# A change to a kernel

A Trainium2 kernel in raw Bass. Each change is traced through the code before it is run; then its result is given, and at the end why.

## The inputs

From the reference program:

~~~python
D_MODEL = 1024
BATCH = 1
SEQ = 256
DEPTH = 2
CONV_WIDTH = D_MODEL // 2
CONV_HEADS = 8
CONV_K = 3
POOL_WIDTH = D_MODEL // 2
POOL_WINDOWS = (2, 4, 8, 16)
POOL_GROUPS = len(POOL_WINDOWS)
POOL_GROUP_DIM = POOL_WIDTH // POOL_GROUPS
MIX_WIDTH = CONV_WIDTH + POOL_WIDTH
IN_COLS = 4 * CONV_WIDTH + 2 * POOL_WIDTH
NORM_EPS = 1e-6
N_MIXERS = 4
HEAD_DIM = 64
Q_BLOCK = 128
D_FF = 2816
EPS = 1e-6
NEG = -1e30
FORCE = 1e9
NSA_HQ = 16
NSA_HKV = 4
CMP_BLOCK = 32
CMP_STRIDE = 16
CMP_HIDDEN = 256
SEL_BLOCK = 64
SEL_TOPK = 16
NSA_WINDOW = 512
NSA_IN = NSA_HQ * HEAD_DIM + 6 * NSA_HKV * HEAD_DIM + 3 * NSA_HQ
DIFF_H = 8
DIFF_IN = 3 * DIFF_H * 2 * HEAD_DIM
GDN_H = 8
GDN_DK = 128
GDN_DV = 128
GDN_CONV = 4
GDN_CHUNK = 64
GDN_QKV = GDN_H * (2 * GDN_DK + GDN_DV)
GDN_IN = GDN_QKV + 2 * GDN_H + GDN_H * GDN_DV
SWA_HQ = 16
SWA_HKV = 4
SWA_WINDOW = 128
SWA_IN = (SWA_HQ + 2 * SWA_HKV) * HEAD_DIM
f32 = jnp.float32
_drawn_inputs = setup_inputs
def setup_inputs(seed=0):
    out = dict(first_inputs(seed))
    for name, value in second_inputs(seed + 1).items():
        if name != "x":
            out[name + "_2"] = value
    return out
def setup_inputs(seed=0):
    import zlib
    import numpy as np
    out = dict(_drawn_inputs(seed))
    spreads = {}
    factors = {'g_post': 2.785,
     'ffn1_norm_2': 5.364,
     'mix_norm_2': 3.338,
     'ffn2_norm_2': 6.351,
     'nsa_q_norm_2': 8.0,
     'nsa_k_norm_2': 8.0,
     'nsa_cmp_pos_2': 8.0,
     'diff_q_norm_2': 5.885,
     'diff_k_norm_2': 7.162,
     'diff_subln_2': 7.621}
    for name, (base, spread) in spreads.items():
        noise = np.random.default_rng([zlib.crc32(name.encode()), seed]).standard_normal(out[name].shape)
        drawn = base * np.exp(spread * noise) if base else spread * noise
        out[name] = __import__('jax').numpy.asarray(drawn.astype(out[name].dtype))
    for name, factor in factors.items():
        out[name] = (out[name] * factor).astype(out[name].dtype)
    return out
~~~

## The kernel

This version passes the check below. Parts that the changes do not touch are left out, as marked.

~~~python
import math
from contextlib import ExitStack
import concourse.bass as bass
from concourse import mybir
from concourse.alu_op_type import AluOpType as ALU
F32 = mybir.dt.float32
F32R = mybir.dt.float32r
I32 = mybir.dt.int32
ACT = mybir.ActivationFunctionType
AX = mybir.AxisListType
P = 128
T = 256
TT = T // P
D = 1024
KD = D // P
# ... lines 16 to 20 left out
DFF = 2816
NPAIR = DFF // 256
# ... lines 23 to 34 left out
SPL = 3
# ... lines 36 to 43 left out
OUT1_ORDER = [2, 3, 0, 1]
# ... lines 45 to 47 left out
CONV_NSA, CONV_NSA_O, CONV_DIFF, CONV_DIFF_O = 3, 4, 7, 8
OUT_BLK, OUT_NSA, OUT_DIFF = (0, 1), 3, 6
OUT_FFN = {0: 2, 1: 4, 2: 5, 3: 7}
class Tally:
    def __init__(self, sem):
        self.sem, self.n, self.it, self.per = sem, 0, None, 0
# ... lines 54 to 57 left out
    def value(self, n):
        return n if self.it is None else n + self.it * self.per
def stream_items():
# ... lines 61 to 68 left out
    for c in OUT1_ORDER:
        items.append(("w", "out1", 0, c))
        if c != OUT1_ORDER[0]:
# ... lines 72 to 78 left out
    items += [("w", "out1", 1, c) for c in OUT1_ORDER]
    def ffn(q):
        got = []
        for j in range(NPAIR):
# ... lines 83 to 85 left out
        return got + [("w", "fout", q, NPAIR - 1)]
# ... lines 87 to 89 left out
    items += [("w", "nsao", c) for c in range(4)]
    items += ffn(1) + ffn(2)
    items += [("w", "diff", c) for c in range(12)]
    items += [("w", "diffo", c) for c in range(4)]
    items += ffn(3)
    return items
def two_blocks_kernel(nc, a, out):
    ctx = ExitStack()
    with ctx:
# ... lines 99 to 102 left out
        x = sb("x", [P, TT, D])
        xn = sb("xn", [P, TT, D])
# ... lines 105 to 111 left out
        sT_hi = sb("sT_hi", [P, KD, T], F32R)
        sT_lo = sb("sT_lo", [P, KD, T], F32R)
# ... lines 114 to 116 left out
        bias_c = sb("bias_c", [P, TT, HQ, NCMP])
        dist = sb("dist", [P, T])
        dist_c = sb("dist_c", [P, TT, NCMP])
# ... lines 120 to 161 left out
        cmp_hi, cmp_lo = (v.rearrange("p k t -> p (k t)")[:, 0:1920]
                          .rearrange("p (k m n) -> p k m n", k=2, m=CMP_TILES) for v in (sT_hi, sT_lo))
        cmp_flat = [v.rearrange("p k t -> p (k t)") for v in (sT_hi, sT_lo)]
# ... lines 165 to 172 left out
        gates = sb("gates", [P, TT, NGATE])
# ... lines 174 to 179 left out
        wtmp = proj[:, TT * NSA_IN:TT * NSA_IN + 512]
        whi_f, hT_hi_f, sT_hi_f, cmp_hi_f = (v.bitcast(F32) for v in (whi[:, :, :], hT_hi[:, :, :], sT_hi[:, :, :], cmp_hi))
        acc = ctx.enter_context(nc.psum_tensor("acc", [P, 8, 512], F32))
# ... lines 183 to 192 left out
        chunk_used = sem("chunk_used")
# ... lines 194 to 197 left out
        mod_ps = sem("mod_ps")
        diag_ready = sem("diag_ready")
        gate_ps = sem("gate_ps")
        gate_sb = sem("gate_sb")
        x_ready = sem("x_ready")
        ss_ready = sem("ss_ready")
# ... lines 204 to 206 left out
        feat_ready = sem("feat_ready")
# ... lines 208 to 211 left out
        y_ps = sem("y_ps")
# ... lines 213 to 215 left out
        dve_step = sem("dve_step")
# ... lines 217 to 250 left out
        w_raw = [r for r, it in enumerate(items) if it[0] == "w"]
        w_at = {items[r][1:]: w for w, r in enumerate(w_raw)}
# ... lines 253 to 259 left out
        def source(item):
            if item[0] == "ada":
                return col_chunk(a["w_ada"][item[1]], item[2] * CC)
            kind, *at = item[1:]
            if kind == "in1":
                return col_chunk(a["w_in"][at[0]], at[1] * CC)
            if kind == "out1":
                return row_chunk(a["w_out"][at[0]], at[1])
            if kind == "fin":
                return col_chunk(ffn_in[at[0]], at[2] * DFF + at[1] * CC)
            if kind == "fout":
                return row_chunk(ffn_out[at[0]], at[1])
            if kind == "nsa":
                return col_chunk(a["nsa_w_in_2"][0], at[0] * CC, NGATE if at[0] == 10 else CC)
            if kind == "cmp":
                return a["nsa_cmp_w1_2"][0, at[0]].rearrange("(k p) n -> p k n", p=P)[:, at[1] * 8:at[1] * 8 + 8, :]
            if kind == "nsao":
                return row_chunk(a["nsa_w_out_2"][0], at[0])
            if kind == "diff":
# ... lines 279 to 285 left out
        out_last = [w_at[k] for k in (("out1", 0, 1), ("out1", 1, 1), ("fout", 0, 10), ("nsao", 3), ("fout", 1, 10),
                                      ("fout", 2, 10), ("diffo", 3), ("fout", 3, 10))]
        def bank_complete(eng, o, k):
            if k < 3:
                eng.wait_ge(y_ps, 3 * o + k + 1)
            else:
                eng.wait_ge(chunk_used, out_last[o] + 1)
        def pair_at(j):
            return 3 * j - 1 if j else 0
        def landed_value(r, it=0):
# ... lines 296 to 298 left out
        def _(sp):
# ... lines 300 to 323 left out
            while r < len(items):
                if items[r][1] == "fin":
                    ffn_loads(items[r][2], r)
                    r += 3 * NPAIR
# ... lines 328 to 332 left out
            for tt in range(TT):
                sp.wait_ge(x_ready, 2 * 7 + tt + 1)
                sp.dma_start(out[0].rearrange("(t p) n -> p t n", p=P)[:, tt], x[:, tt, :]).then_inc(out_stored, 16)
            sp.wait_ge(out_stored, 16 * TT)
        @block.gpsimd
        def _(pool):
# ... lines 339 to 375 left out
            step(nc.gpsimd.iota(dist_c[:, :, :], pattern=[[P, TT], [-16, NCMP]], base=-31, channel_multiplier=1,
                                allow_small_or_imprecise_dtypes=True))
            def pooling(l):
                p0 = pf[:, 16:20, :]
                src, dst = p0, pool_a
                for g, d in enumerate((1, 2, 4, 8)):
                    step(nc.gpsimd.tensor_copy(dst[:, g:4, 0:d], src[:, g:4, 0:d]))
                    step(nc.gpsimd.tensor_tensor(dst[:, g:4, d:T], src[:, g:4, d:T], src[:, g:4, 0:T - d], ALU.add))
                    src, dst = dst, (pool_b if dst is pool_a else pool_a)
                for g, w in enumerate(WINDOWS):
# ... lines 386 to 405 left out
            pool.wait_ge(x_ready, 4)
            for h in range(HQ):
# ... lines 408 to 412 left out
                step(nc.gpsimd.affine_select(out=bias_c[:, :, h, :], in_=bias_c[:, :, h, :], compare_op=ALU.is_ge,
                                             fill=NEG, base=-31, pattern=[[P, TT], [-16, NCMP]],
# ... lines 415 to 427 left out
            nc.gpsimd.affine_select(out=dist_c[:, :, :], in_=dist_c[:, :, :], compare_op=ALU.is_ge, fill=0.0,
                                    base=-31, pattern=[[P, TT], [-16, NCMP]],
                                    channel_multiplier=1).then_inc(bias_ready, 1)
        nsa_steps = [(b, hkv, tt) for b in ("sel", "win") for hkv in range(HKV) for tt in range(TT)]
        nsa_steps += [("cmp", half, tt) for half in range(2) for tt in range(TT)]
        diff_steps = [("diff", hp, tt) for hp in range(DIFF_H // 2) for tt in range(TT)]
        NS = len(nsa_steps)
        att_steps = nsa_steps + diff_steps
        NA = len(att_steps)
        pj = proj[:, 0:TT * NSA_IN].rearrange("p (t n) -> p t n", t=TT)
        vblk = pj[0:8 * NCMP, :, 1024:1536]
        pd = proj[:, :].rearrange("p (t n) -> p t n", t=TT)
# ... lines 440 to 443 left out
        def _(act):
# ... lines 445 to 449 left out
            def split_hi(w, it=0, n=CH):
                r = w_raw[w]
                act.wait_ge(raw_landed[r % RAW], landed_value(r, it))
                if w >= SPL:
                    act.wait_ge(chunk_used, it * 6 + (w - SPL + 1))
                nc.scalar.activation(whi[:, w % SPL, 0:n], raw[:, r % RAW, 0:n], ACT.Copy).then_inc(hi_ready, 1)
            def split_to(w):
# ... lines 457 to 464 stand in the diff
                    act.sem_inc(ss_ready, 1)
            def to_features(f, dst, scale=None, shift=None):
                for kt in range(KD):
                    if kt % 2 == 0:
                        act.wait_ge(turned, 4 * f + kt // 2 + 1)
                    src = acc[:, kt // 2, (kt % 2) * T:(kt % 2) * T + T]
                    if shift is not None:
                        nc.scalar.activation(h1[:, kt, :], src, ACT.Identity, bias=shift(kt), scale=scale(kt))\
                          .then_inc(feat_hi, 1)
                    elif scale is not None:
# ... lines 475 to 477 left out
            def ffn(q):
                w0 = w_at[("fin", q, 0, 0)]
                def silu_pair(j, it=0):
                    act.wait_ge(chunk_used, it * 6 + (w0 + pair_at(j) + 1))
                    act.wait_ge(gated, it * 2 + (NPAIR * q + j))
                    nc.scalar.activation(silu_a[:, j % 2, :], acc[:, (2 * j) % 4, :], ACT.Silu).then_inc(silu_ready, 1)
                for j in range(2):
                    split_to(w0 + pair_at(j) + LEAD)
                    silu_pair(j)
                split_to(w0 + 4 + LEAD)
# ... lines 488 to 493 left out
                split_to(w0 + 29 + LEAD)
                silu_pair(10)
                split_to(w0 + 31 + LEAD)
            def evict(n, w, dst, func=ACT.Copy, width=None):
                act.wait_ge(chunk_used, w + 1)
                src = acc[:, n % 4, :]
                if width is not None:
                    src = src.rearrange("p (t n) -> p t n", t=TT)[:, :, 0:width]
                nc.scalar.activation(dst, src, func).then_inc(proj_ready, 1)
            act.wait_ge(c_ps, 1)
            nc.scalar.activation(cact[:, :], acc[:, 7, 0:KD], ACT.Silu).then_inc(cact_ready, 1)
            nc.scalar.activation(lam_s[:, 7:8], acc[:, 7, 0:1], ACT.Copy).then_inc(silu_ready, 1)
            for l in range(2):
                if l == 0:
                    act.wait_ge(x_landed, 16)
                    for tt in range(TT):
# ... lines 510 to 517 stand in the diff
                for n, c in enumerate(IN1_ORDER):
                    w = w_at[("in1", l, c)]
                    split_to(w + LEAD)
                    func = ACT.Silu if c in (6, 7, 10, 11) else ACT.Copy
                    evict(n, w, proj[:, c * 512:(c + 1) * 512], func)
                act.wait_ge(gate_ps, l + 1)
                nc.scalar.activation(gate_row[:, :], acc[:, 4:6, :].rearrange("p b n -> p (b n)"), ACT.Copy)\
                  .then_inc(gate_sb, 1)
                for c in OUT1_ORDER[:3]:
                    split_to(w_at[("out1", l, c)] + LEAD)
                for tt in range(TT):
                    bank_complete(act, l, 2 * tt + 1)
                    step(nc.scalar.activation(scratch[:, tt * D:(tt + 1) * D],
# ... lines 531 to 540 stand in the diff
            def turn_out(n, dst, gain, who):
                for b in range(n):
                    yield b
            def attention(first, last):
                for i in range(first, last + 4):
                    if i >= first + 4 and att_steps[i - 4][0] == "diff":
                        j = i - 4
# ... lines 548 to 554 left out
                        if j >= NA - TT:
# ... lines 556 to 558 left out
                    if first + 2 <= i < last + 2:
# ... lines 560 to 562 left out
                        if j >= first + 2:
                            act.wait_ge(pv_ps, j - 1)
                        if s[0] == "cmp":
                            nc.scalar.activation(pT[0:8 * NCMP, j % 2, 0:P], acc[0:8 * NCMP, 4, 0:P], ACT.Copy)\
                              .then_inc(pT_act, 1)
                        else:
                            n = (4 if s[0] != "diff" else 2) * nk(s)
# ... lines 570 to 575 stand in the diff
                        b = i % 3
                        if s[0] == "cmp":
                            nc.scalar.activation(sc[:, b, 0:8 * NCMP], sc[:, b, 0:8 * NCMP], ACT.Exp)\
                              .then_inc(probs, 1)
                        else:
                            for m in range(4):
                                v = sc[:, b, m * nk(s):(m + 1) * nk(s)]
                                ins = nc.scalar.activation(v, v, ACT.Exp, bias=nmax[:, b, m:m + 1],
# ... lines 584 to 590 stand in the diff
                split_to(w + LEAD)
                if n in (8, 9):
                    tt = n - 8
                    act.wait_ge(proj_ready, 24 + 8)
                    act.wait_ge(cmpr_ready, 2)
                    if tt:
                        act.wait_ge(sq_free, 1)
# ... lines 598 to 601 left out
                if c in (4, 5):
                    act.wait_ge(chunk_used, w + 1)
                    for tt in range(TT):
# ... lines 605 to 620 left out
            split_to(w_at[("cmp", 0, 0)] + LEAD)
# ... lines 622 to 624 left out
            for kv in range(2):
                for half in range(2):
                    split_to(w_at[("cmp", kv, half)] + LEAD)
            for kv in range(2):
                act.wait_ge(chunk_used, w_at[("cmp", kv, 1)] + 1)
# ... lines 630 to 652 left out
            for e in range(2):
                half = slice(e * DH, (e + 1) * DH)
                nc.scalar.activation(kblk[half, :, e * NCMP:(e + 1) * NCMP],
                                     acc[half, 4, P:P + HKV * NCMP].rearrange("p (h n) -> p h n", h=HKV), ACT.Copy,
                                     scale=colB[half, B_NK:B_NK + 1]).then_inc(cmp_sb, 1)
            attention(0, NS)
            to_features(CONV_NSA_O, sT_hi)
            for c in range(3):
# ... lines 661 to 667 stand in the diff
                split_to(min(w + LEAD, w_at[("diff", 11)]))
                if n in (8, 9):
                    tt = n - 8
                    act.wait_ge(proj_ready, 35 + 8)
                    if tt:
                        act.wait_ge(sq_free, 2 + tt)
                    nc.scalar.activation(scratch[:, 0:2 * D], pd[:, tt, 0:2 * D], ACT.Square).then_inc(qsq_ready, 1)
# ... lines 675 to 683 left out
            attention(NS, NA)
            to_features(CONV_DIFF_O, sT_hi, scale=lambda kt: gsub[:, 0:1])
            for c in range(3):
                split_to(w_at[("diffo", c)] + LEAD)
            ffn_all(3)
        @block.vector
        def _(dve):
# ... lines 691 to 719 left out
            def stream_to(w):
                end = w_raw[min(w, NW - 1)] + 1
                while raw_at[0] < end:
                    r = raw_at[0]
                    if items[r][0] == "ada":
                        accumulate_ada(r, items[r][1], items[r][2])
                    else:
                        split_lo(r, size(items[r]), w_raw.index(r))
                    raw_at[0] += 1
# ... lines 729 to 740 left out
            def normalise(n_ss, tiles=range(TT)):
                for tt in tiles:
                    dve.wait_ge(ss_ready, n_ss + tt + 1)
                    rsqrt(rs[:, tt:tt + 1], stat[:, tt:tt + 1], 1, 1.0 / D)
                    nc.vector.tensor_scalar(xn[:, tt, :], x[:, tt, :], rs[:, tt:tt + 1], None, ALU.mult)\
                      .then_inc(xn_ready, 1)
            def to_features(f, dst_hi, dst_lo, scale=None):
                for kt in range(KD):
                    if kt % 2 == 0:
                        dve.wait_ge(feat_hi, 8 * f + kt + 2)
                    src = acc[:, kt // 2, (kt % 2) * T:(kt % 2) * T + T]
                    if scale is not None:
                        nc.vector.scalar_tensor_tensor(out=dst_lo[:, kt, :], in0=src, scalar=scale(kt),
                                                       in1=dst_hi[:, kt, :], op0=ALU.mult, op1=ALU.subtract)\
                          .then_inc(feat_ready, 1)
# ... lines 756 to 762 stand in the diff
                        xv = x[:, tt, nh * 512:(nh + 1) * 512]
                        ins = nc.vector.scalar_tensor_tensor(out=xv, in0=acc[:, 4 + 2 * tt + nh, :], scalar=factor,
                                                             in1=xv, op0=ALU.mult, op1=ALU.add)
# ... lines 766 to 772 stand in the diff
                    dve.wait_ge(silu_ready, it * 2 + (NPAIR * q + j + 2))
                    dve.wait_ge(chunk_used, it * 6 + (w0 + pair_at(j) + 2))
                    dve.wait_ge(s_ready, it * 2 + (8 + NPAIR * q + j))
                    nc.vector.tensor_tensor(sact[:, :], silu_a[:, j % 2, :], acc[:, (2 * j + 1) % 4, :],
                                            ALU.mult).then_inc(gated, 1)
                    dve.wait_ge(gated, it * 2 + (NPAIR * q + j + 2))
                    at = slice(2 * (j % 2), 2 * (j % 2) + 2)
                    sv = sact.rearrange("p (k t) -> p k t", t=T)
                    step(nc.vector.tensor_copy(sT_hi[:, at, :], sv))
                    nc.vector.tensor_tensor(sT_lo[:, at, :], sv, sT_hi_f[:, at, :], ALU.subtract).then_inc(s_ready, 1)
                for j in range(2):
                    stream_to(w0 + pair_at(j) + 1 + LEAD)
                    gate_pair(j)
                stream_to(w0 + 4 + LEAD)
# ... lines 787 to 796 left out
                stream_to(w0 + 30 + LEAD)
                gate_pair(10)
                stream_to(w0 + 31 + LEAD)
# ... lines 800 to 805 left out
            normalise(0, [0])
            ada_chunks(1)
            normalise(0, [1])
# ... lines 809 to 814 left out
            def modulation(l, part):
                dve.wait_ge(mod_ps, 2 * l + part + 1)
                if part == 0:
                    step(nc.vector.tensor_tensor(mod[:, 0:16], acc[:, 6 if l == 0 else 0, 0:16], colB[:, 24 * l:24 * l + 16], ALU.add))
                    step(nc.vector.tensor_copy(shift1[:, l, :], mod[:, 0:8]))
                    step(nc.vector.scalar_tensor_tensor(out=gain1[:, l, :], in0=mod[:, 8:16], scalar=1.0,
                                                        in1=colA[:, A_GPRE + 8 * l:A_GPRE + 8 * l + 8], op0=ALU.add,
                                                        op1=ALU.mult))
                    dve.sem_inc(diag_ready, 1)
                else:
                    step(nc.vector.tensor_tensor(mod[:, 16:24], acc[:, 4, 16:24],
                                                 colB[:, 24 * l + 16:24 * l + 24], ALU.add))
                    step(nc.vector.tensor_tensor(gate_col[:, :], mod[:, 16:24],
                                                 colA[:, A_GPOST + 8 * l:A_GPOST + 8 * l + 8], ALU.mult))
                    for kt in range(KD):
                        ins = nc.vector.tensor_scalar(diag[:, kt * P:(kt + 1) * P], ident[:, :],
                                                      gate_col[:, kt:kt + 1], None, ALU.mult)
                        step(ins)
                    dve.sem_inc(diag_ready, 2)
            def y_split(k0, n):
                for k in range(k0, k0 + n, 2):
                    step(nc.vector.tensor_copy(sT_hi[:, k:k + 2, :], y1[:, k:k + 2, :]))
                    nc.vector.tensor_tensor(sT_lo[:, k:k + 2, :], y1[:, k:k + 2, :], sT_hi_f[:, k:k + 2, :],
                                            ALU.subtract).then_inc(s_ready, 1)
            n_ss = 0
            x_updates = 0
            n_proj = 0
            for l in range(2):
                if l == 0:
# ... lines 844 to 852 stand in the diff
                    nc.vector.tensor_tensor(hT_lo[:, kt, :], h1[:, kt, :], hT_hi_f[:, kt, :], ALU.subtract)\
                      .then_inc(feat_ready, 1)
                for n, c in enumerate(IN1_ORDER):
                    stream_to(w_at[("in1", l, c)] + LEAD)
                    if n == 0 and l == 0:
                        dve.wait_ge(consts_ready, 1)
                        step(nc.vector.reciprocal(pos1[:, :], pos1[:, :]))
                        for g, w in enumerate(WINDOWS):
# ... lines 861 to 879 left out
                    if n == 6:
                        modulation(l, 1)
# ... lines 882 to 886 left out
                    dve.wait_ge(proj_ready, n_proj + 11 + hf)
                    step(nc.vector.tensor_tensor(y1[:, 2 * hf:2 * hf + 2, :], v1[:, 2 * hf:2 * hf + 2, :],
                                                 pf[:, 4 + 2 * hf:6 + 2 * hf, :], ALU.mult))
                    y_split(2 * hf, 2)
                n_proj += 12
                for c in OUT1_ORDER[:3]:
# ... lines 893 to 916 stand in the diff
                O = acc[:, 6 + j % 2, :]
                if s[0] == "cmp":
                    half, tt = s[1:]
                    step(nc.vector.reciprocal(rw[:, 0:8], psums[:, j % 4, 0:8]))
                    step(nc.vector.tensor_tensor(
                        rw[:, 0:8], rw[:, 0:8],
# ... lines 923 to 931 left out
                tt, nh, h0 = s[2], 4, 4 * s[1]
                ps = psums[:, j % 4, 0:nh]
                gv = gates[:, tt, 3 * h0:3 * (h0 + nh)].rearrange("p (h e b) -> p e h b", e=2, b=3)[:, :, :, br]
                step(nc.vector.reciprocal(rw[:, 0:nh], ps))
                rv = rw[:, 0:nh].rearrange("p (e h) -> p e h", e=2)
                step(nc.vector.tensor_tensor(rv, rv, gv, ALU.mult))
                ov = xn[:, tt, h0 * DH:(h0 + nh) * DH].rearrange("p (h e d) -> p e h d", e=2, d=DH)
# ... lines 939 to 945 left out
                else:
                    step(ins)
                    nc.vector.tensor_tensor(ov, ov, wtmp[:, 0:nh * DH].rearrange("p (e h d) -> p e h d", e=2, d=DH),
                                            ALU.add).then_inc(combined, 1)
                dve.wait_ge(combined, j + 1)
            def attention(first, last):
                for i in range(first, last + (4 if first == 0 else 1)):
                    if i >= first + 4 and first == 0:
                        combine(i - 4)
                    if i < last:
# ... lines 956 to 988 left out
                    if first < i <= last:
# ... lines 990 to 999 left out
                        elif s[0] == "diff":
# ... lines 1001 to 1005 left out
                                                                scalar=lam_s[:, 5:6], in1=ps[:, 0:2], op0=ALU.mult,
                                                                op1=ALU.mult))
                            for h in range(2):
                                ins = nc.vector.scalar_tensor_tensor(out=pv[:, h, :], in0=pv[:, 2 + h, :],
                                                                     scalar=ps[:, 8 + h:9 + h], in1=pv[:, h, :],
                                                                     op0=ALU.mult, op1=ALU.add)
# ... lines 1012 to 1019 stand in the diff
                if n == 4:
                    for kv in range(2):
                        for hb in range(2):
                            dve.wait_ge(kc_ps, 2 * kv + hb + 1)
                            step(nc.vector.tensor_copy(
                                kcT[DH:P, kv, 2 * hb:2 * hb + 2, 0:T - 1],
# ... lines 1026 to 1047 left out
                if n == 10:
                    for tt in range(TT):
# ... lines 1050 to 1059 left out
            stream_to(w_at[("cmp", 0, 0)] + LEAD)
# ... lines 1061 to 1064 left out
            stream_to(w_at[("cmp", 0, 1)] + LEAD)
            stream_to(w_at[("cmp", 1, 0)] + LEAD)
            stream_to(w_at[("cmp", 1, 1)] + LEAD)
# ... lines 1068 to 1089 left out
                    acc[0:8 * NCMP, 7, f * DH:(f + 1) * DH].unsqueeze(1).to_broadcast(shape),
                    vmask[:, :].unsqueeze(2).to_broadcast(shape), ALU.mult).then_inc(vblk_ready, 1)
            dve.wait_ge(bias_ready, 1)
            attention(0, NS)
            for tt in range(TT):
                dve.sem_inc(xn_ready, 1)
# ... lines 1096 to 1107 stand in the diff
                stream_to(w_at[("diff", min(n + LEAD, 11))])
                if n in (8, 9):
                    tt = n - 8
                    dve.wait_ge(qsq_ready, 4 + tt + 1)
                    step(nc.vector.tensor_reduce(out=stat[:, 32 * tt:32 * tt + 32],
                                                 in_=scratch[:, 0:2 * D].rearrange("p (g d) -> p g d", d=DH),
                                                 axis=AX.X, op=ALU.add))
# ... lines 1115 to 1117 left out
                for tt in range(TT if n == 10 else 0):
# ... lines 1119 to 1121 left out
            for b in (5, 7, 1, 3):
                dve.wait_ge(qk_turned, 8 + DIFF_BANKS.index(b) + 1)
                dst = (qT if b < 4 else kT)[:, 2 * (b % 4):2 * (b % 4) + 2, :]
                gcol = gq[:, 1:2] if b < 4 else colB[:, B_DK:B_DK + 1]
                nc.vector.tensor_scalar(dst, acc[:, b, :].rearrange("p (h t) -> p h t", h=2), gcol, None,
                                        ALU.mult).then_inc(qk_dve, 1)
            dve.wait_ge(gexp_ready, 3)
# ... lines 1129 to 1134 stand in the diff
                                             in_=scratch[:, tt * D:(tt + 1) * D].rearrange("p (g d) -> p g d", d=P),
                                             axis=AX.X, op=ALU.add))
                rsqrt(rs[:, 8 * tt:8 * tt + 8], stat[:, 8 * tt:8 * tt + 8], 8, 1.0 / P)
                ov = xn[:, tt, :].rearrange("p (h d) -> p h d", d=P)
                ro = rs[:, 8 * tt:8 * tt + 8].unsqueeze(2).to_broadcast([P, DIFF_H, P])
                nc.vector.tensor_tensor(ov, ov, ro, ALU.mult).then_inc(xn_ready, 1)
# ... lines 1141 to 1147 stand in the diff
            def turn(f):
                for tt in range(TT):
                    pe.wait_ge(xn_ready, 2 * f + tt + 1)
                    for kt in range(KD):
                        ins = nc.tensor.transpose(acc[:, kt // 2, (kt % 2) * T + tt * P:(kt % 2) * T + tt * P + P],
                                                  xn[:, tt, kt * P:(kt + 1) * P], ident[:, :])
                        if tt == 1 and kt % 2 == 1:
                            ins.then_inc(turned, 1)
            def chunk_ready(w, it=0):
                pe.wait_ge(raw_done, it * 6 + (w_raw[w] + 1))
            def cols_by_tokens(w, bank, it=0, first=None):
                s = w % SPL
                hi = whi[:, s, :].rearrange("p (k n) -> p k n", k=8)
                lo = wlo[:, s, :].rearrange("p (k n) -> p k n", k=8)
                for ft in range(2):
                    o = acc[:, bank, ft * T:(ft + 1) * T]
                    cs = slice(ft * P, (ft + 1) * P)
                    for kt in range(KD):
                        if first is not None and ft == 0 and kt % 2 == 0:
                            pe.wait_ge(feat_ready, 8 * first + kt + 2)
                        nc.tensor.matmul(o, hi[:, kt, cs], hT_hi[:, kt, :], start=kt == 0, stop=False)
                        nc.tensor.matmul(o, hi[:, kt, cs], hT_lo[:, kt, :], start=False, stop=False)
                        ins = nc.tensor.matmul(o, lo[:, kt, cs], hT_hi[:, kt, :], start=False, stop=kt == KD - 1)
                ins.then_inc(chunk_used, 1)
            def tokens_by_cols(w, bank, n=CC, first=None):
                s = w % SPL
                hi = whi[:, s, 0:8 * n].rearrange("p (k n) -> p k n", k=8)
                lo = wlo[:, s, 0:8 * n].rearrange("p (k n) -> p k n", k=8)
                for tt in range(TT):
                    o = acc[:, bank, tt * T:tt * T + n]
                    ts = slice(tt * P, (tt + 1) * P)
                    for kt in range(KD):
                        if first is not None and tt == 0 and kt % 2 == 0:
                            pe.wait_ge(feat_ready, 8 * first + kt + 2)
                        nc.tensor.matmul(o, hT_hi[:, kt, ts], hi[:, kt, :], start=kt == 0, stop=False)
# ... lines 1183 to 1205 stand in the diff
            pe.wait_ge(params_landed, 16 * N_PARAMS)
            nc.tensor.transpose(acc[:, 4, 0:A_N], rowsA[0:A_N, :], ident[0:A_N, 0:A_N])
            nc.tensor.transpose(acc[:, 5, 0:B_N], rowsB[0:B_N, :], ident[0:B_N, 0:B_N]).then_inc(cols_ready, 1)
            def sum_modulation(l, part):
                pe.wait_ge(ada_ready, 2 * l + part)
                b = 4 if part else 0
                for j in (range(0, 16) if part == 0 else range(16, 24)):
# ... lines 1213 to 1216 left out
                pe.wait_ge(raw_done, r + 1)
                for j in (2 * r, 2 * r + 1):
                    ins = nc.tensor.matmul(acc[:, 6, j:j + 1], acc_ada[:, j * P:(j + 1) * P], ones[:, 0:1],
                                           start=True, stop=True)
                if r == 4:
                    turn(0)
            ins.then_inc(mod_ps, 1)
            n_s = n_proj = 0
            for l in range(2):
                if l:
                    turn(l)
                for n, c in enumerate(IN1_ORDER):
                    w = w_at[("in1", l, c)]
                    chunk_ready(w)
                    if n >= 4:
                        pe.wait_ge(proj_ready, n_proj + n - 3)
                    cols_by_tokens(w, n % 4, first=l if n == 0 else None)
                    if n == 6:
                        pe.wait_ge(wsmall_landed, 48)
# ... lines 1236 to 1241 left out
                        sum_modulation(l, 1)
                    if n == 10:
                        pe.wait_ge(diag_ready, 3 * (l + 1) if l == 0 else 6)
                        for nh in range(2):
                            ins = nc.tensor.matmul(acc[:, 4 + nh, :], ones[:, :], diag[:, nh * 512:(nh + 1) * 512],
                                                   start=True, stop=True)
# ... lines 1248 to 1258 stand in the diff
            def ffn(q, n_s):
                f = CONV_FFN[q]
                turn(f)
                w0 = w_at[("fin", q, 0, 0)]
                def in_chunk(j, half, it=0):
                    w = w0 + pair_at(j) + half
# ... lines 1265 to 1275 stand in the diff
                    if j:
                        down(0)
                with pe.Fori(0, 4) as it:
                    for j in (2, 3):
                        in_chunk(j, 0, it)
                        in_chunk(j, 1, it)
# ... lines 1282 to 1289 stand in the diff
                n = nk(s)
                if s[0] == "cmp":
                    pe.wait_ge(cmp_sb, 3)
                    for p4 in range(4):
                        pair = 4 * s[1] + p4
                        ins = nc.tensor.matmul(acc[:, b, p4 * 2 * n:(p4 + 1) * 2 * n],
# ... lines 1296 to 1351 left out
            def attention(first, last):
                n_mixed = 0 if first == 0 else 4
                for i in range(first, last + 3):
                    if i < last:
# ... lines 1356 to 1358 left out
                    if first + 2 <= i < last + 2:
# ... lines 1360 to 1375 left out
            n_s += NPAIR
            turn(CONV_NSA)
            for n, c in enumerate(NSA_ORDER):
                w = w_at[("nsa", c)]
                chunk_ready(w)
# ... lines 1381 to 1383 left out
                if n == 3:
                    for kv in range(2):
                        pe.wait_ge(proj_ready, n_proj + kv + 1)
                        for h in range(HKV):
                            for tt in range(TT):
# ... lines 1389 to 1396 left out
            for kv in range(2):
                for half in range(2):
                    w = w_at[("cmp", kv, half)]
                    chunk_ready(w)
                    hi = whi[:, w % SPL, :].rearrange("p (k n) -> p k n", k=8)
                    lo = wlo[:, w % SPL, :].rearrange("p (k n) -> p k n", k=8)
                    o = acc[:, 4 + kv, 0:CMP_HIDDEN]
                    for k in range(8):
# ... lines 1405 to 1407 left out
                        nc.tensor.matmul(o, bh, hi[:, k, :], start=m == 0, stop=False)
                        nc.tensor.matmul(o, bh, lo[:, k, :], start=False, stop=False)
                        ins = nc.tensor.matmul(o, bl, hi[:, k, :], start=False, stop=m == 15)
                    ins.then_inc(chunk_used, 1)
# ... lines 1412 to 1416 left out
            for pair in range(8):
                for tt in range(TT):
# ... lines 1419 to 1421 left out
            def turn_keys(b):
                for h in range(HKV):
# ... lines 1424 to 1426 left out
                    for tt in range(TT):
# ... lines 1428 to 1450 left out
                                       stop=True)
            ins.then_inc(vsel_ps, 1)
            pe.wait_ge(kcn_ready, 2)
            nc.tensor.transpose(acc[:, 4, P:P + rows], kcn.rearrange("p c d -> p (c d)"), ident[0:rows, 0:rows])\
              .then_inc(kcn_ps, 1)
            pe.wait_ge(qk_act, 4)
# ... lines 1457 to 1467 stand in the diff
            n_s += NPAIR
            turn(CONV_DIFF)
            for n in range(12):
                w = w_at[("diff", n)]
                chunk_ready(w)
                if n >= 4:
# ... lines 1474 to 1477 left out
            for bank in DIFF_BANKS:
                if bank < 4:
                    pe.wait_ge(proj_ready, n_proj - 3 + bank)
                for pair in (2 * bank, 2 * bank + 1):
                    for tt in range(TT):
                        ins = turn_heads(pd[:, tt, pair * P:(pair + 1) * P], bank, pair, tt)
                ins.then_inc(qk_turned, 1)
            pe.wait_ge(qk_act, 8)
# ... lines 1486 to 1496 stand in the diff
         "ffn1_norm_2", "ffn1_w_in_2", "ffn1_w_out_2", "mix_norm_2", "ffn2_norm_2", "ffn2_w_in_2", "ffn2_w_out_2",
         "nsa_w_in_2", "nsa_w_out_2", "nsa_q_norm_2", "nsa_k_norm_2", "nsa_cmp_pos_2", "nsa_cmp_w1_2",
         "nsa_cmp_w2_2", "diff_w_in_2", "diff_w_out_2", "diff_q_norm_2", "diff_k_norm_2", "diff_lambda_2",
         "diff_subln_2"]
def kernel(**inputs):
    import numpy as _np
# ... lines 1503 to 1507 left out
    for name in _USED:
        arr = _np.ascontiguousarray(inputs[name])
        arrays[f"in_{name}_dram"] = arr
        args[name] = nc.dram_tensor(f"in_{name}_dram", arr.shape, _mybir.dt.from_np(arr.dtype),
                                    kind="ExternalInput").ap()
    out = nc.dram_tensor("out_dram", (1, T, D), F32, kind="ExternalOutput").ap()
# ... lines 1514 to 1516 left out
~~~

## The check

Each version is built for the chip and then run in the instruction-level simulator with its race detector on. The run must end, and the outputs must be finite and agree with the reference within bounds. A version can fail by a data race, a semaphore race, a deadlock, NaN or inf, wrong values, a read of memory that it has not written, or a refusal by the build. The simulator fills memory that was never written with NaN and refuses most reads of bytes that still belong to an earlier tile.

## Change 1, to the kernel above

~~~diff
--- before.py
+++ after.py
@@ -457,8 +457,8 @@
                 while split_at[0] <= min(w, NW - 1):
                     split_hi(split_at[0], n=size(items[w_raw[split_at[0]]]))
                     split_at[0] += 1
-            def sumsq(n_x, n_ss):
-                for tt in range(TT):
+            def sumsq(n_x, tiles=range(TT)):
+                for tt in tiles:
                     act.wait_ge(x_ready, 2 * n_x + tt + 1)
                     step(nc.scalar.activation(scratch[:, tt * D:(tt + 1) * D], x[:, tt, :], ACT.Square,
                                               accum_out=stat[:, tt:tt + 1]))
@@ -510,8 +510,6 @@
                         step(nc.scalar.activation(scratch[:, tt * D:(tt + 1) * D], x[:, tt, :], ACT.Square,
                                                   accum_out=stat[:, tt:tt + 1]))
                         act.sem_inc(ss_ready, 1)
-                else:
-                    sumsq(1 - 1, None)
                 split_to(w_at[("in1", l, IN1_ORDER[0])])
                 act.wait_ge(diag_ready, 1 if l == 0 else 4)
                 to_features(l, hT_hi, scale=lambda kt: gain1[:, l, kt:kt + 1], shift=lambda kt: shift1[:, l, kt:kt + 1])
@@ -531,10 +529,12 @@
                                               acc[:, 4 + 2 * tt:6 + 2 * tt, :].rearrange("p b n -> p (b n)"),
                                               ACT.Square, accum_out=stat[:, 2 + tt:3 + tt]))
                     act.sem_inc(ss_ready, 1)
+                    sumsq(l, [tt])
             ffn_x = {0: 1, 1: 3, 2: 4, 3: 6}
             gain_of = {0: A_F1, 1: A_F2, 2: A_F1 + KD, 3: A_F2 + KD}
             def ffn_all(q):
-                sumsq(ffn_x[q], None)
+                if q:
+                    sumsq(ffn_x[q])
                 g0 = gain_of[q]
                 to_features(CONV_FFN[q], hT_hi, scale=lambda kt: colA[:, g0 + kt:g0 + kt + 1])
                 ffn(q)
@@ -570,6 +570,8 @@
                             nc.scalar.activation(pT[:, j % 2, 0:n],
                                                  acc[:, 4:6, :].rearrange("p b n -> p (b n)")[:, 0:n],
                                                  ACT.Copy).then_inc(pT_act, 1)
+                            if i >= NA:
+                                split_to(w_at[("diffo", i - NA)])
                     if i < last:
                         s = att_steps[i]
                         act.wait_ge(scored, i + 1)
@@ -584,7 +586,7 @@
                                                            accum_out=psums[:, i % 4, m:m + 1])
                             ins.then_inc(probs, 1)
             ffn_all(0)
-            sumsq(2, None)
+            sumsq(2)
             to_features(CONV_NSA, hT_hi, scale=lambda kt: colA[:, A_MIX + kt:A_MIX + kt + 1])
             for n, c in enumerate(NSA_ORDER):
                 w = w_at[("nsa", c)]
@@ -661,7 +663,7 @@
                 split_to(w_at[("nsao", c)] + LEAD)
             ffn_all(1)
             ffn_all(2)
-            sumsq(5, None)
+            sumsq(5)
             to_features(CONV_DIFF, hT_hi, scale=lambda kt: colA[:, A_MIX + KD + kt:A_MIX + KD + kt + 1])
             for n in range(12):
                 w = w_at[("diff", n)]
@@ -756,7 +758,7 @@
                     else:
                         nc.vector.tensor_tensor(dst_lo[:, kt, :], src, dst_hi[:, kt, :], ALU.subtract)\
                           .then_inc(feat_ready, 1)
-            def residual(o, factor):
+            def residual(o, factor, n_ss=None):
                 for tt in range(TT):
                     for nh in range(2):
                         bank_complete(dve, o, 2 * tt + nh)
@@ -766,7 +768,9 @@
                         if nh == 0:
                             step(ins)
                     ins.then_inc(x_ready, 1)
-                dve.wait_ge(x_ready, 2 * (o + 1))
+                    dve.wait_ge(x_ready, 2 * o + tt + 1)
+                    if n_ss is not None:
+                        normalise(n_ss, [tt])
             def ffn(q):
                 w0, r0 = w_at[("fin", q, 0, 0)], w_raw[w_at[("fin", q, 0, 0)]]
                 def gate_pair(j, it=0):
@@ -844,9 +848,8 @@
                     ada_chunks(3)
                     modulation(0, 0)
                     stream_to(0)
-                else:
-                    normalise(n_ss)
-                n_ss += 2
+                if l == 0:
+                    n_ss += 2
                 for kt in range(KD):
                     dve.wait_ge(feat_hi, 8 * l + kt + 1)
                     step(nc.vector.tensor_copy(hT_hi[:, kt, :], h1[:, kt, :]))
@@ -893,24 +896,24 @@
                     stream_to(w_at[("out1", l, c)] + LEAD)
                 dve.wait_ge(gate_sb, l + 1)
                 for tt in range(TT):
-                    dve.wait_ge(ss_ready, n_ss + tt + 1)
+                    dve.wait_ge(ss_ready, n_ss + 1)
                     step(nc.vector.tensor_tensor(
                         xn[:, tt, :], acc[:, 4 + 2 * tt:6 + 2 * tt, :].rearrange("p b n -> p (b n)"),
                         gate_row[:, :], ALU.mult))
                     rsqrt(rs[:, 2 + tt:3 + tt], stat[:, 2 + tt:3 + tt], 1, 1.0 / D)
                     nc.vector.scalar_tensor_tensor(out=x[:, tt, :], in0=xn[:, tt, :], scalar=rs[:, 2 + tt:3 + tt],
                                                    in1=x[:, tt, :], op0=ALU.mult, op1=ALU.add).then_inc(x_ready, 1)
-                n_ss += 2
-                dve.wait_ge(x_ready, 2 * (l + 1))
+                    dve.wait_ge(x_ready, 2 * l + tt + 1)
+                    normalise(n_ss + 1 - tt, [tt])
+                    n_ss += 2
                 if l == 0:
                     modulation(1, 0)
             gain_of = {0: A_F1, 1: A_F2, 2: A_F1 + KD, 3: A_F2 + KD}
             def ffn_all(q, n_ss):
-                normalise(n_ss)
                 g0 = gain_of[q]
                 to_features(CONV_FFN[q], hT_hi_f, hT_lo, scale=lambda kt: colA[:, g0 + kt:g0 + kt + 1])
                 ffn(q)
-                residual(OUT_FFN[q], 0.5)
+                residual(OUT_FFN[q], 0.5, n_ss if q < 3 else None)
             def combine(j):
                 s = att_steps[j]
                 dve.wait_ge(pv_ps, j + 1)
@@ -1012,8 +1015,6 @@
                             ins.then_inc(mixed, 1)
             ffn_all(0, n_ss)
             n_ss += 2
-            normalise(n_ss)
-            n_ss += 2
             to_features(CONV_NSA, hT_hi_f, hT_lo, scale=lambda kt: colA[:, A_MIX + kt:A_MIX + kt + 1])
             for n, c in enumerate(NSA_ORDER):
                 stream_to(w_at[("nsa", c)] + LEAD)
@@ -1096,12 +1097,11 @@
             to_features(CONV_NSA_O, sT_hi_f, sT_lo)
             for c in range(3):
                 stream_to(w_at[("nsao", c)] + LEAD)
-            residual(OUT_NSA, 1.0)
+            residual(OUT_NSA, 1.0, n_ss)
+            n_ss += 2
             ffn_all(1, n_ss)
             n_ss += 2
             ffn_all(2, n_ss)
-            n_ss += 2
-            normalise(n_ss)
             n_ss += 2
             to_features(CONV_DIFF, hT_hi_f, hT_lo, scale=lambda kt: colA[:, A_MIX + KD + kt:A_MIX + KD + kt + 1])
             for n in range(12):
@@ -1129,6 +1129,7 @@
             step(nc.vector.tensor_tensor(lam_s[:, 4:5], lam_s[:, 3:4], lam_s[:, 2:3], ALU.subtract))
             step(nc.vector.tensor_scalar(lam_s[:, 5:6], lam_s[:, 4:5], LAM_INIT, None, ALU.subtract))
             attention(NS, NA)
+            stream_to(w_at[("diffo", 1)])
             for tt in range(TT):
                 dve.wait_ge(osq_ready, tt + 1)
                 step(nc.vector.tensor_reduce(out=stat[:, 8 * tt:8 * tt + 8],
@@ -1141,7 +1142,8 @@
             to_features(CONV_DIFF_O, sT_hi_f, sT_lo, scale=lambda kt: gsub[:, 0:1])
             for c in range(3):
                 stream_to(w_at[("diffo", c)] + LEAD)
-            residual(OUT_DIFF, 1.0)
+            residual(OUT_DIFF, 1.0, n_ss)
+            n_ss += 2
             ffn_all(3, n_ss)
         @block.tensor
         def _(pe):
@@ -1183,23 +1185,32 @@
                         nc.tensor.matmul(o, hT_hi[:, kt, ts], lo[:, kt, :], start=False, stop=False)
                         ins = nc.tensor.matmul(o, hT_lo[:, kt, ts], hi[:, kt, :], start=False, stop=kt == KD - 1)
                 ins.then_inc(chunk_used, 1)
-            def out_chunk(w, kts, start, stop):
+            def out_tile(w, kts, tt, start=False, last=False):
                 s = w % SPL
                 hi = whi[:, s, :].rearrange("p (k n) -> p k n", k=2)
                 lo = wlo[:, s, :].rearrange("p (k n) -> p k n", k=2)
+                ts = slice(tt * P, (tt + 1) * P)
+                for nh in range(2):
+                    o = acc[:, 4 + 2 * tt + nh, :]
+                    ns = slice(nh * 512, (nh + 1) * 512)
+                    for k in range(2):
+                        sh, sl = sT_hi[:, kts[k], ts], sT_lo[:, kts[k], ts]
+                        nc.tensor.matmul(o, sh, hi[:, k, ns], start=start and k == 0, stop=False)
+                        nc.tensor.matmul(o, sh, lo[:, k, ns], start=False, stop=False)
+                        ins = nc.tensor.matmul(o, sl, hi[:, k, ns], start=False, stop=last and k == 1)
+                    if last and tt + nh < 2:
+                        ins.then_inc(y_ps, 1)
+                if tt == TT - 1:
+                    ins.then_inc(chunk_used, 1)
+            def out_chunk(w, kts, start):
                 for tt in range(TT):
-                    ts = slice(tt * P, (tt + 1) * P)
-                    for nh in range(2):
-                        o = acc[:, 4 + 2 * tt + nh, :]
-                        ns = slice(nh * 512, (nh + 1) * 512)
-                        for k in range(2):
-                            sh, sl = sT_hi[:, kts[k], ts], sT_lo[:, kts[k], ts]
-                            nc.tensor.matmul(o, sh, hi[:, k, ns], start=start and k == 0, stop=False)
-                            nc.tensor.matmul(o, sh, lo[:, k, ns], start=False, stop=False)
-                            ins = nc.tensor.matmul(o, sl, hi[:, k, ns], start=False, stop=stop and k == 1)
-                        if stop and tt + nh < 2:
-                            ins.then_inc(y_ps, 1)
-                ins.then_inc(chunk_used, 1)
+                    out_tile(w, kts, tt, start=start)
+            def out_last_two(w, kts, wait_for_last):
+                for tt in range(TT):
+                    out_tile(w, kts[0], tt)
+                    if tt == 0:
+                        wait_for_last()
+                    out_tile(w + 1, kts[1], tt, last=True)
             pe.wait_ge(consts_ready, 2)
             pe.wait_ge(c_landed, 16)
             nc.tensor.transpose(acc[:, 7, 0:KD], rowsC[:, :], ident[0:KD, 0:KD]).then_inc(c_ps, 1)
@@ -1248,11 +1259,15 @@
                         ins.then_inc(gate_ps, 1)
                 n_proj += 12
                 pe.wait_ge(gate_sb, l + 1)
-                for n, c in enumerate(OUT1_ORDER):
-                    w = w_at[("out1", l, c)]
-                    chunk_ready(w)
+                def ready(n):
+                    chunk_ready(w_at[("out1", l, OUT1_ORDER[n])])
                     pe.wait_ge(s_ready, n_s + n + 1)
-                    out_chunk(w, [2 * c, 2 * c + 1], n == 0, n == 3)
+                kts = [[2 * c, 2 * c + 1] for c in OUT1_ORDER]
+                for n in range(2):
+                    ready(n)
+                    out_chunk(w_at[("out1", l, OUT1_ORDER[n])], kts[n], n == 0)
+                ready(2)
+                out_last_two(w_at[("out1", l, OUT1_ORDER[2])], kts[2:], lambda: ready(3))
                 n_s += 4
                 if l == 0:
                     sum_modulation(1, 0)
@@ -1265,11 +1280,15 @@
                     chunk_ready(w, it)
                     pe.wait_ge(gated if half else silu_ready, it * 2 + (NPAIR * q + j))
                     cols_by_tokens(w, (2 * j + half) % 4, first=f if j + half == 0 else None)
-                def down(j, it=0):
+                def down_ready(j, it=0):
                     w = w0 + 3 * j + 4 if j < NPAIR - 1 else w0 + 32
                     chunk_ready(w, it)
                     pe.wait_ge(s_ready, it * 2 + (n_s + j + 1))
-                    out_chunk(w, [2 * (j % 2), 2 * (j % 2) + 1], j == 0, j == NPAIR - 1)
+                    return w
+                def pair_tiles(j):
+                    return [2 * (j % 2), 2 * (j % 2) + 1]
+                def down(j, it=0):
+                    out_chunk(down_ready(j, it), pair_tiles(j), j == 0)
                 for j in range(2):
                     in_chunk(j, 0)
                     in_chunk(j, 1)
@@ -1282,8 +1301,16 @@
                         down(j - 1, it)
                 in_chunk(10, 0)
                 in_chunk(10, 1)
-                down(9)
-                down(10)
+                out_last_two(down_ready(9), [pair_tiles(9), pair_tiles(10)], lambda: down_ready(10))
+            def attention_out(kind, f):
+                def ready(n):
+                    chunk_ready(w_at[(kind, n)])
+                    pe.wait_ge(feat_ready, 8 * f + 2 * n + 2)
+                for n in range(2):
+                    ready(n)
+                    out_chunk(w_at[(kind, n)], [2 * n, 2 * n + 1], n == 0)
+                ready(2)
+                out_last_two(w_at[(kind, 2)], [[4, 5], [6, 7]], lambda: ready(3))
             def scores(i):
                 s = att_steps[i]
                 b = 2 * (i % 2)
@@ -1457,11 +1484,7 @@
             pe.wait_ge(qk_dve, 4)
             attention(0, NS)
             turn(CONV_NSA_O)
-            for n in range(4):
-                w = w_at[("nsao", n)]
-                chunk_ready(w)
-                pe.wait_ge(feat_ready, 8 * CONV_NSA_O + 2 * n + 2)
-                out_chunk(w, [2 * n, 2 * n + 1], n == 0, n == 3)
+            attention_out("nsao", CONV_NSA_O)
             ffn(1, n_s)
             n_s += NPAIR
             ffn(2, n_s)
@@ -1486,11 +1509,7 @@
             pe.wait_ge(qk_dve, 8)
             attention(NS, NA)
             turn(CONV_DIFF_O)
-            for n in range(4):
-                w = w_at[("diffo", n)]
-                chunk_ready(w)
-                pe.wait_ge(feat_ready, 8 * CONV_DIFF_O + 2 * n + 2)
-                out_chunk(w, [2 * n, 2 * n + 1], n == 0, n == 3)
+            attention_out("diffo", CONV_DIFF_O)
             ffn(3, n_s)
 N_PARAMS = 18
 _USED = ["x", "c", "w_ada", "b_ada", "g_pre", "w_in", "w_conv", "w_pool", "pool_scale", "w_out", "g_post",
~~~

### Trace

1. Hunks in order.
- ACT `sumsq` takes `tiles`; touches `x_ready`, `scratch`, `stat`, `ss_ready`.
- ACT layer 1 head loses `sumsq(1 - 1, None)`.
- ACT layer tail gains `sumsq(l, [tt])` after each y square; `ffn_all` skips it for q=0.
- ACT attention gains `split_to(w_at[("diffo", i - NA)])`; touches `whi`, `hi_ready`.
- ACT `sumsq(2)`, `sumsq(5)`: signature only.
- DVE `residual` gains per-tile `normalise`: `rs`, `xn`, `xn_ready`.
- DVE layer 1 head loses `normalise(n_ss)`; `n_ss += 2` becomes l=0 only.
- DVE layer tail: `ss_ready` waits renumbered, `normalise` moved into the tile loop, before `modulation(1, 0)`.
- DVE later normalises removed, `n_ss` moved; `stream_to(diffo 1)` added after attention.
- PE `out_chunk` split into `out_tile`, `out_last_two`: banks 4..7, `y_ps`, `chunk_used`.
- PE block, ffn and attention output projections use them.

2. `ss_ready` counts. The initial squares give 1, 2. The layer 0 tail on ACT produces 3 (y, tile 0), 4 (x, tile 0), 5 (y, tile 1), 6 (x, tile 1). DVE has `n_ss`=2: it waits 3, then `normalise(n_ss + 1 - tt, [tt])` = normalise(3,[0]) waits 3+0+1=4. `n_ss`=4: it waits 5, then normalise(4,[1]) waits 4+1+1=6. Layer 1 starts at `n_ss`=6 with no head increment: waits 7, 8, 9, 10. The counts agree.

3. Later counts. `ffn_all(0, 10)` runs `residual(2, 0.5, 10)`, waiting 11, 12; ACT `sumsq(2)` waits `x_ready` 5, 6 and yields 11, 12. NSA residual 3 uses 12 with `sumsq(3)`; ffn 1 uses 14 with `sumsq(4)`; ffn 2 uses 16 with `sumsq(5)`; diff uses 18 with `sumsq(6)`, giving 19, 20. ffn 3 passes None. `x_ready` waits are `2 * o + tt + 1`, one per update. All agree.

4. Could the tile-0 handshake deadlock? ACT increments `ss_ready` to 3, then waits `x_ready` 1. DVE waits 3, updates x, increments `x_ready` to 1, then waits 4. ACT squares x and increments to 4. Neither waits on something behind the other. In the ffn, ACT reaches `sumsq` after `split_to(w0+31+LEAD)`, and DVE reaches `residual` after its matching `stream_to`. LEAD's value is left out. With LEAD 2 the split needs `chunk_used` ≥ w0+31, met by in-chunk 30, before the last two. This closes for that value.

5. `out_last_two`, ffn. Chunk w0+31 (j=9) reads sT tiles [2,3]; w0+32 (j=10) reads [0,1]. Both are live at once in slots w%3, which differ. PE order: w31 tile 0, `down_ready(10)`, w32 tile 0 (`y_ps` twice), w31 tile 1 (`chunk_used`), w32 tile 1 (`y_ps` on nh=0, then `chunk_used`). Per output that is three `y_ps`, matching `3 * o + k + 1`, and k=3 is `chunk_used` at `out_last`+1. `chunk_used` still rises in chunk order. out1 uses `w + 1`, consecutive because ada items do not count in `w_at`.

6. PSUM in the tails. ACT or DVE reads banks 4, 5 for tile 0 while PE writes 6, 7. The Trainium skill (PSUM page) makes the collision unit a bank by quadrant, so different banks are safe. ACT's read of banks 4, 5 precedes DVE's by `ss_ready` 3; tile 1 likewise by 5. No conflict here.

7. The new `start` flags: n==0 starts each of banks 4..7 once; `out_last_two` passes start False; `last` stops on the second chunk. Accumulation is unchanged in content, only its order across banks differs.

8. What did the removed head `normalise` also order? PE after the layer 0 output runs `sum_modulation(1, 0)`, with `b = 4 if part else 0`, so b=0: columns 0..15 of bank 0. Then l=1 begins with `if l: turn(l)`. `turn(1)` waits only `pe.wait_ge(xn_ready, 2 * f + tt + 1)` = 3 for tile 0, and its kt=0 transpose writes `acc[:, 0, 0:128]`. DVE reads the modulation in `modulation(1, 0)`: `tensor_tensor(mod[:, 0:16], acc[:, 6 if l == 0 else 0, 0:16], ...)`, bank 0 columns 0..15.

9. Before the change the DVE order was: x updates, `modulation(1, 0)` (its bank 0 read inside a `step`), then `normalise`, which raised `xn_ready` to 3. So PE's wait for 3 followed the read. Is this still so? Now the DVE order for l=0 is: x tile 0, `normalise(3,[0])` with `xn_ready`=3, x tile 1, `normalise(4,[1])` with `xn_ready`=4, then `if l == 0: modulation(1, 0)`. Both increments precede the read. PE may pass 3, and even 4, before DVE has read bank 0.

10. Does another wait hold PE? `sum_modulation` waits `ada_ready` 2, and `modulation(1, 0)` itself has no streaming in front of it, so those ada chunks were accumulated by the `stream_to` calls before the tail; that wait gives no order with the later read. Lines 1213 to 1216 are left out; they hold the loop's matmul body and lead to the next loop, and no printed wait there names the read. `mod_ps` orders PE's matmul before DVE's read, not the read before the transpose. `diag_ready`, which `modulation(1, 0)` raises to 4, is awaited by ACT before `to_features(1)` and by PE only at n == 10, both after `turn(1)`. Nothing printed orders transpose against read.

11. How likely is the overlap? After `xn_ready`=3 DVE still has tile 1: the gate multiply of 1024 columns, an rsqrt, an x update, a wait on ACT's square (`ss_ready` 6) and another normalise. PE needs only the rest of tile 1, the small modulation matmuls and then the transposes. PE needs nothing from DVE for tile 1's projections. PE would therefore normally overwrite bank 0 columns 0..15 with x transposes before `mod[:, 0:16]` is formed, and shift/gain for layer 1 would be wrong too. The unordered pair exists on every schedule.

12. Remaining places. The ffn residuals have no PSUM read after `normalise` on banks 0..3: silu and gate reads there precede `s_ready`, which PE awaited. `residual` reads only 4..7. The early `diffo` splits, i=NA and NA+1, take chunks 0 and 1, needing `chunk_used` through diff 10, already met; DVE's `stream_to(diffo 1)` follows. Whether attention reuses those weight slots is in left-out lines.

13. Weighing. Counts, `y_ps`, accumulation and handshakes hold. The moved normalise in block 0 frees PE to write bank 0 before DVE reads the layer 1 modulation from the same bytes. That is a PSUM write-after-read race between PE and DVE, met at the second layer's start, before any wrong value is compared. Forecast: data race.

Verdict before the run: it fails with a data race (chance of passing: 5 in 100).

### Result

The version failed with a data race.

~~~text
PsumBankConflict: PSUM bank conflict (core 0): DVE READ(acc) and the earlier PE WRITE(acc) both use PSUM bank 0, partitions 0-31, and nothing orders them: the earlier instruction is PE instruction #739 and engine DVE is only synchronized with PE instructions through #737.
Prior Instruction I-5280 :  PE Matmult out=[dt.float32@acc_set+256:[[4096, 128], [1, 128]]] in=[dt.float32@ident_set:[[128, 128], [1, 128]], dt.float32@xn_set+128:[[2048, 128], [1, 128]]] start_tensor_calc=True stop_tensor_calc=True is_transpose=True tile_size=(128, 128) tile_position=(0, 0) 
Current Instruction I-2756 : DVE TensorTensor wait:S[mod_ps]>=3 out=[dt.float32@mod_set:[[24, 128], [1, 16]]] in=[dt.float32@acc_set:[[4096, 128], [1, 16]], dt.float32@colB_set+24:[[87, 128], [1, 16]]] op=AluOpType.add  update:S[dve_step]++1
~~~

## Trying a fix

Steps 8 to 10 found this. The PE line, #739, is the kt=1 transpose of turn(1), at acc+256 in bank 0; the DVE line is modulation(1, 0), waiting mod_ps>=3. Its diag_ready increment to 4 follows that read, so turn(1) should await it.

~~~diff
--- before.py
+++ after.py
@@ -1236,4 +1236,5 @@
             for l in range(2):
                 if l:
+                    pe.wait_ge(diag_ready, 4)
                     turn(l)
                 for n, c in enumerate(IN1_ORDER):
~~~

The count reaches 1, 3 and then 4, the last after the completed bank 0 read. The wait cannot close a cycle: DVE needs mod_ps 3, which PE raises before turn(1), and the increment to 6 needs later PE work. Both normalises stay early, and the later residual tails show no similar read. The risk is a second fault in the early diffo splits, whose surrounding attention lines are left out. Chance of passing: 85 in 100.

The patched version passed the check.

The pass confirms the order and the count of 4, and that the early `diffo` splits, which the forecast left open, bring no fault in the simulator; the patched version was not run on a chip. The patch cures the fault. It gives up layer 1's tile 0 transposes running beside DVE's tile 1 work and `modulation(1, 0)`; those into banks 1 to 3 did not need the wait. The early normalises stay.

## Why change 1 failed

A semaphore wait orders only what is itself ordered before the increment. Before the change, layer 1's `normalise(n_ss)` came after `modulation(1, 0)`, so the `xn_ready` wait in `turn(1)` protected the read by position alone.

A chip could be harmed: the Trainium skill (PSUM page) says a TensorE write and a VectorE read in one bank and quadrant at once raise `PSUM_COLLISION` and spoil data, and the kt=0 transpose may overwrite the sixteen columns.

The trace in hindsight. The forecast was right, by the right cause. Steps 8 to 10 decided it. Step 8 names the kt=0 transpose; the message reports the kt=1 one, in the same bank.

Step 10 is false in "both after `turn(1)`" as to ACT: no printed wait places ACT's wait for 4 after `turn(1)`. The conclusion stands.

Step 4 assumed LEAD is 2, which is not printed; step 12 left the attention weight slots open. The patched version, which keeps those lines, settles both doubts for the simulator. Step 11's timing was a guess, though the message does call the transpose the earlier of the two.

To carry over. When a change moves a producer's increment earlier, list every access that the old position placed before it, and check that each of them still has an order against every conflicting access that the waiter may now make earlier. In PSUM, two engines' accesses conflict when they share a bank and quadrant, even at different columns.
